# A change to a kernel

A Trainium2 kernel in Tile. Each change is traced through the code before it is run; then its result is given, and at the end why.

## The inputs

From the reference program:

~~~python
D_MODEL = 1024
BATCH = 1
SEQ = 128
DEPTH = 4
DEC_BATCH = 1
DEC_SEQ = 512
PAST_LEN = 128
GRID_W = 64
N_MIXERS = 4
N_REPEAT = DEPTH // N_MIXERS
HEAD_DIM = 64
N_HEADS = D_MODEL // HEAD_DIM
N_KV_HEADS = N_HEADS // 4
Q_BLOCK = 128
NA_WIN_ROWS = 8
NA_WIN_COLS = 16
NA_QCOLS = 16
NA_KCOLS = 32
SWA_WINDOW = 128
MLA_Q_LORA = 256
MLA_KV_LORA = 128
MLA_NOPE = 64
MLA_ROPE = 32
MLA_V = 64
FFN_HIDDEN = ((8 * D_MODEL + 3 * 256 - 1) // (3 * 256)) * 256
ROPE_THETA = 10000.0
EPS = 1e-6
NEG_INF = -1e30
kernel_name = 'hybrid_dit_prefix_context_step'
~~~

The reference program's inputs, by name, type and shape:

~~~text
x_prompt: float32 [1, 128, 1024]
x_sample: float32 [1, 512, 1024]
cache_na_k: float32 [1, 1, 128, 16, 64]
cache_na_v: float32 [1, 1, 128, 16, 64]
cache_swa_k: float32 [1, 1, 128, 4, 64]
cache_swa_v: float32 [1, 1, 128, 4, 64]
cache_mla_ckv: float32 [1, 1, 128, 128]
cache_mla_kpe: float32 [1, 1, 128, 32]
cache_gqa_k: float32 [1, 1, 128, 4, 64]
cache_gqa_v: float32 [1, 1, 128, 4, 64]
c: float32 [1, 1024]
c_ctx: float32 [1024]
norm1_g: float32 [4, 1024]
norm2_g: float32 [4, 1024]
w_mod: float32 [4, 1024, 6144]
b_mod: float32 [4, 6144]
na_w_qkv: float32 [1, 1024, 3072]
na_q_g: float32 [1, 64]
na_k_g: float32 [1, 64]
na_rpb: float32 [1, 16, 15, 31]
na_w_o: float32 [1, 1024, 1024]
swa_w_qkv: float32 [1, 1024, 1536]
swa_q_g: float32 [1, 64]
swa_k_g: float32 [1, 64]
swa_sink: float32 [1, 16]
swa_w_o: float32 [1, 1024, 1024]
mla_w_dq: float32 [1, 1024, 256]
mla_q_lora_g: float32 [1, 256]
mla_w_uq: float32 [1, 256, 1536]
mla_q_nope_g: float32 [1, 64]
mla_q_pe_g: float32 [1, 32]
mla_w_dkv: float32 [1, 1024, 160]
mla_kv_lora_g: float32 [1, 128]
mla_k_pe_g: float32 [1, 32]
mla_w_ukv: float32 [1, 128, 2048]
mla_k_nope_g: float32 [1, 64]
mla_w_o: float32 [1, 1024, 1024]
gqa_w_qkv: float32 [1, 1024, 1536]
gqa_q_g: float32 [1, 64]
gqa_k_g: float32 [1, 64]
gqa_w_o: float32 [1, 1024, 1024]
ffn_w_gate: float32 [4, 1024, 2816]
ffn_w_up: float32 [4, 1024, 2816]
ffn_w_down: float32 [4, 2816, 1024]
~~~

## The kernel

This version passes the check below. Parts that the changes do not touch are left out, as marked.

~~~python
import contextlib
import itertools
import numpy as np
import concourse.bass as bass
from concourse import mybir
F32 = mybir.dt.float32
F32R = mybir.dt.float32r
AF = mybir.ActivationFunctionType
ALU = mybir.AluOpType
AX = mybir.AxisListType
P = 128
D = 1024
ND = 8
NL = 512
NP = 128
T = 640
NTT = 5
DEPTH = 4
NH = 16
HD = 64
HID = 2816
NF = 22
EPS = 1e-6
NEG = -1e30
COLS = ((0, 320), (320, 640))
PERM64 = np.array([*range(0, 16), *range(32, 48), *range(16, 32), *range(48, 64)])
PERM32 = np.array([*range(0, 8), *range(16, 24), *range(8, 16), *range(24, 32)])
NAME = ("na", "swa", "mla", "gqa")
BLK = 512
SLOTS = 4
MORE = {"whi": 5, "wlo": 5, "sum": 4}
PAIRS = ((0, 3), (3, 6), (6, 9), (9, 11))
HALF = ND // 2
LAST, EDGE = 2, 2
MODW, BURST = 256, 4
LEADS = ((3, 2, 1), (3, 2, 1), None, (3.5, 2.25, 1))
AHEAD = 100
def _kp(w):
    n = w.shape[1]
    return w.reshape(-1, P, n).transpose(1, 0, 2)
def weight_plan():
    plan = []
    def add(key, k, n, fn):
        plan.append((key, k, n, fn))
    def head_cols(base, g, perm):
        return np.concatenate([base + (4 * g + i) * HD + perm for i in range(4)])
    def pick(name, cols):
        return lambda a: _kp(a[name][0])[:, :, cols]
    for L in range(DEPTH):
        if L == 2:
            def low(a):
                w = np.concatenate([a["mla_w_dq"][0], a["mla_w_dkv"][0]], axis=1)
                return _kp(w)[:, :, np.concatenate([np.arange(384), 384 + PERM32])]
# ... lines 54 to 60 left out
        else:
# ... lines 62 to 68 left out
            for g in range(4):
                if L or g:
                    add((L, "q", g), 8, 256, pick(name, head_cols(0, g, perm)))
                if L == 0 and g:
                    add((L, "k", g), 8, 256, pick(name, head_cols(1024, g, perm)))
                if L == 0:
                    add((L, "v", g), 8, 256, pick(name, 2048 + 256 * g + np.arange(256)))
        for d in range(ND):
            add((L, "wo", d), 8, P, pick(NAME[L] + "_w_o", np.arange(d * P, d * P + P)))
        for f in range(NF):
            for nm in ("gate", "up"):
                add((L, nm, f), 8, P,
                    lambda a, L=L, nm=nm, f=f: _kp(a["ffn_w_" + nm][L][:, f * P:(f + 1) * P]))
        for p, (i0, i1) in enumerate(PAIRS):
            for d in range(ND):
                rows = np.concatenate([np.arange(f * P, (f + 1) * P) for i in range(i0, i1) for f in (i, i + NF // 2)])
                add((L, "down", p, d), 2 * (i1 - i0), P,
                    lambda a, L=L, d=d, rows=rows: _kp(a["ffn_w_down"][L][rows, d * P:(d + 1) * P]))
    return plan
PLAN = weight_plan()
WIDX, NBLK = {}, 0
# ... lines 90 to 93 left out
COL = {"na_q": 0, "na_k": 1, "mla_qn": 2, "mla_kn": 3, "cq0": 4, "cq1": 5, "ckv": 6}
NCOL = 7
ROW_SPEC = [[("na_k_g", 64)],
# ... lines 97 to 100 left out
ROW, NROW = {}, [0]
# ... lines 102 to 106 left out
def rope_tables(half):
    quarter = half // 2
    inv = (np.float32(10000.0) ** (-np.arange(quarter, dtype=np.float32) / np.float32(quarter))).astype(np.float32)
    t = np.arange(NL)
    ang = np.concatenate([(t // 64).astype(np.float32)[:, None] * inv,
                          (t % 64).astype(np.float32)[:, None] * inv], axis=1)
    c = np.ones((T, half), np.float32)
    s = np.zeros((T, half), np.float32)
    c[:NL] = np.cos(ang)
    s[:NL] = np.sin(ang)
    tab = np.concatenate([c, c, -s, s], axis=1).astype(np.float32)
    return np.ascontiguousarray(tab.reshape(NTT, P, 4 * half).transpose(1, 0, 2))
# ... lines 119 to 132 left out
def swa_masks():
    q = np.arange(P)[:, None]
    k = np.arange(P)[None]
    left = np.where(k >= q, 0.0, NEG)
    right = np.where(k <= q, 0.0, NEG)
    z = np.zeros((P, P))
    return np.concatenate([z, left, z, right, z], axis=1).astype(np.float32)
def to_perm(a):
    return a.reshape(8, 8, 8, *a.shape[1:]).swapaxes(0, 1).reshape(a.shape)
def host_arrays(a):
# ... lines 143 to 152 left out
    def fm(x):
        return np.ascontiguousarray(x.T.reshape(ND, P, -1).transpose(1, 0, 2))
# ... lines 155 to 164 left out
    cols = [np.tile(a[n][0], 2) for n in ("na_q_g", "na_k_g", "mla_q_nope_g", "mla_k_nope_g")]
    cols += [a["mla_q_lora_g"][0, :P], a["mla_q_lora_g"][0, P:], a["mla_kv_lora_g"][0]]
    h["cols"] = np.ascontiguousarray(np.stack(cols, axis=1))
    for L in range(DEPTH):
# ... lines 169 to 189 left out
    def kdup(k, perm):
        kt = k[0, 0][:, :, perm].transpose(2, 1, 0)
        return np.ascontiguousarray(np.concatenate([kt, kt], axis=0))
# ... lines 193 to 202 left out
OUTS = {"y": (P, ND, T), "nk0": (P, 1024), "nv0": (P, 1024), "nk1": (P, 256), "nv1": (P, 256),
        "nckv": (P, 128), "nkpe": (P, 32), "nk3": (P, 256), "nv3": (P, 256)}
def host_results(r):
    y = r["y"].transpose(1, 0, 2).reshape(D, T).T
    inv64, inv32 = np.argsort(PERM64), np.argsort(PERM32)
    def heads(x, n, inv=None):
        x = x.reshape(P, n, HD)
        if inv is not None:
            x = x[:, :, inv]
        return np.ascontiguousarray(x[None, None])
    return (np.ascontiguousarray(y[NL:])[None], np.ascontiguousarray(y[:NL])[None],
            heads(r["nk0"], 16), heads(r["nv0"], 16), heads(r["nk1"], 4, inv64), heads(r["nv1"], 4),
            np.ascontiguousarray(r["nckv"][None, None]), np.ascontiguousarray(r["nkpe"][:, inv32][None, None]),
            heads(r["nk3"], 4, inv64), heads(r["nv3"], 4))
class Net:
    def __init__(self, nc, tc, a, o, depth=DEPTH):
        self.nc, self.tc, self.a, self.o, self.depth = nc, tc, a, o, depth
        self.flip, self.flop = 0, 0
        self.slots(None)
    def mm(self, out, lhsT, rhs, start, stop):
        self.nc.tensor.matmul(out, lhsT=lhsT, rhs=rhs, start=start, stop=stop, skip_group_check=True)
    def alt(self, out, in_, share=0.5):
        self.flip += share
        if self.flip >= 1:
            self.flip -= 1
            self.nc.scalar.copy(out, in_)
        else:
            self.nc.vector.tensor_copy(out, in_)
    def banks(self, kind):
        self.kind = {"ffn": {"big": (1, 6), "sm": (1, 2)}, "narrow": {"S": (1, 3), "tp": (1, 2), "sm": (1, 3)},
                     "wide": {"S": (2, 2), "tp": (1, 2), "sm": (1, 2)}}[kind]
        return self.tc.tile_pool(name=f"ps_{kind}", bufs=1, reuse_waits="tile", space=bass.MemoryType.PSUM)
    def ps(self, name="sm"):
        n, bufs = self.kind[name]
        return self.psum.tile([P, 512] if n == 1 else [P, 2, 512], F32, tag=name, name=name, bufs=bufs)
    def weights(self, key, part=None):
        i, k, n, per = WIDX[key]
        nc, out = self.nc, []
        for j, k0 in enumerate(range(0, k, per)):
            if part not in (None, j):
                continue
            w = (min(k0 + per, k) - k0) * n
            raw = self.slot("raw")
            nc.sync.dma_start(raw[:, :w], self.a["wall"][i + j, :, :w])
            self.flop += 0 if self.more else 1
            hi, lo = self.two(raw[:, :w], nc.gpsimd if self.flop >= 1 else nc.vector)
            self.flop -= self.flop >= 1
            out += [(hi[:, c:c + n], lo[:, c:c + n]) for c in range(0, w, n)]
        return out
    def two(self, raw, eng):
        hi, lo = (self.slot(n)[:, :raw.shape[1]] for n in ("whi", "wlo"))
        self.nc.scalar.copy(hi, raw)
        eng.tensor_tensor(lo, raw, hi.bitcast(F32), ALU.subtract)
        return hi, lo
    def slots(self, more):
        self.more = more
        self.free = {n: [f"{n}{i}" for i in range(SLOTS)] for n in ("raw", "whi", "wlo")}
        if more:
            for n, k in MORE.items():
                self.free[n] = self.free.get(n, []) + [f"{n}_{i}" for i in range(k)]
    def slot(self, name):
        tag = self.free[name].pop(0)
        self.free[name].append(tag)
        pool = self.more if "_" in tag else self.wp
        return pool.tile([P, BLK], F32 if name in ("raw", "sum") else F32R, tag=tag, name=name)
    def row(self, name):
        o, w = ROW[name]
        return self.rows[:, o:o + w]
    def load_rows(self, L, pool):
        self.rows = self.load("rows", [P, NROW[L]], self.a[f"rows{L}"], pool)
    def col(self, name):
        i = COL[name]
        return self.cols[:, i:i + 1]
    def run(self):
        nc, tc = self.nc, self.tc
        with tc.tile_pool(name="const", bufs=1, reuse_waits="tile") as self.cp, \
                tc.tile_pool(name="wp", bufs=1, reuse_waits="tile") as self.wp:
            self.constants()
            for L in range(self.depth):
                self.layer(L)
    def load(self, name, shape, src, pool=None, dt=F32):
        t = (pool or self.cp).tile(shape, dt, tag=name, name=name)
        self.nc.sync.dma_start(t, src)
        return t
    def constants(self):
        nc, a, cp = self.nc, self.a, self.cp
        cond = self.load("cond", [P, 2 * ND + 30], a["cond"])
        self.silu = nc.scalar.activation(cond, cond, AF.Silu)
        self.cond = cond
        self.x = cp.tile([P, ND, T], F32, tag="x", name="x")
        self.rstd = cp.tile([P, T], F32, tag="rstd", name="rstd")
        self.mods = {}
        self.mod_done = {}
        self.sq = {}
    def more_constants(self):
        nc, a, cp = self.nc, self.a, self.cp
        consts = self.load("consts", [P, 264], a["consts"])
        self.ident, self.ones, self.sel = consts[:, :P], consts[:, P:2 * P], consts[:, 2 * P:]
        self.bmod = self.load("bmod", [P, DEPTH, 48], a["bmod"])
        self.ng = self.load("ng", [P, DEPTH, 2, ND], a["ng"])
        self.cols = self.load("cols", [P, NCOL], a["cols"])
        self.eps = cp.tile([P, 1], F32, tag="eps", name="eps")
        nc.vector.memset(self.eps, EPS)
        nc.vector.tensor_scalar(self.col("na_q"), self.col("na_q"), HD ** -0.5, None, ALU.mult)
        nc.vector.scalar_tensor_tensor(self.col("mla_qn"), self.col("mla_qn"), 96 ** -0.5, self.col("mla_kn"),
                                       ALU.mult, ALU.mult)
    def mod_tiles(self, L):
        if L not in self.mods:
            self.mods[L] = (self.cp.tile([P, 48, 2], F32, tag="mod", name="mod", bufs=2),
                            self.cp.tile([P, 2, ND, 2], F32, tag="moda", name="moda", bufs=2))
        return self.mods[L]
    def mod_first(self, b, pool):
# ... lines 315 to 318 left out
        for k in range(ND):
            raw = pool.tile([P, 512], F32, tag="raw1", name="raw1", bufs=12)
# ... lines 321 to 323 left out
        ev = pool.tile([P, P], F32, tag="modev", name="modev", bufs=2)
# ... lines 325 to 327 left out
        def pick(x):
            return x.rearrange("p (s d) c -> p s d c", s=2)[:, :, 2 * b:2 * b + 2]
# ... lines 330 to 334 left out
    def mod_part(self, L, c0, pool):
# ... lines 336 to 347 left out
        ev = pool.tile([P, w], F32, tag="modev", name="modev")
# ... lines 349 to 351 left out
        for i in range(n):
            self.mm(tp[:, 8 * i:8 * i + 8], ev[:, i * P:(i + 1) * P], self.sel, True, True)
        for i in range(n):
            b = self.bmod[:, L, f0 + i:f0 + 4 * n:n].unsqueeze(2).to_broadcast([P, 4, 2])
            nc.vector.tensor_tensor(mod[:, f0 + i:f0 + 4 * n:n], tp[:, 8 * i:8 * i + 8].rearrange(
                "p (j c) -> p j c", j=4), b, ALU.add)
        for m, at in ((0, 8), (1, 32)):
            lo, hi = max(at, f0), min(at + ND, f0 + 4 * n)
            if lo < hi:
                g = self.ng[:, L, m, lo - at:hi - at].unsqueeze(2).to_broadcast([P, hi - lo, 2])
                nc.vector.scalar_tensor_tensor(moda[:, m, lo - at:hi - at], mod[:, lo:hi], 1.0, g, ALU.add, ALU.mult)
        yield
    def mod_load(self, pool):
        if self.mod_todo:
            L, c, k0 = self.mod_todo.pop(0)
            raws = []
            for k in range(k0, k0 + BURST):
                raws.append(pool.tile([P, 4 * MODW], F32, tag="rawm", name="rawm", bufs=BURST))
                self.nc.sync.dma_start(raws[-1], self.a["wmod"][L, k * P:(k + 1) * P, c:c + 4 * MODW])
            self.mod_raw.append(raws)
    def mod_parts(self, L, c0, c1, pool):
        self.mod_done[L] = c1
        cs = range(c0, c1, 4 * MODW)
        self.mod_todo, self.mod_raw = [(L, c, k0) for c in cs for k0 in range(0, ND, BURST)], []
        self.mod_load(pool)
        yield
        for c in cs:
            yield from self.mod_part(L, c, pool)
    def fill(self, n):
        for _ in range(n):
            while self.filler:
                try:
                    next(self.filler[0])
                    break
                except StopIteration:
                    self.filler.pop(0)
    def flush(self):
        while self.filler:
            self.fill(1)
    def mcol(self, L, i, d, c):
        return self.mods[L][0][:, 8 * i + d, c:c + 1]
    def stat(self, pool, d, halves=(0, 1), src=None):
        nc = self.nc
        c0, c1 = COLS[halves[0]][0], COLS[halves[-1]][1]
        if d not in self.sq:
            self.sq[d] = pool.tile([P, T], F32, tag="t", name="t", bufs=4)
        sq, acc = self.sq[d], self.sq[0]
        for s, s0, s1 in src or [(self.x[:, d, c0:c1], c0, c1)]:
            nc.scalar.activation(sq[:, s0:s1], s, AF.Square)
        if 0 < d < ND - 1:
            self.last = nc.vector.tensor_tensor(acc[:, c0:c1], acc[:, c0:c1], sq[:, c0:c1], ALU.add)
        elif d == ND - 1:
            out = [self.ps("big" if "big" in self.kind else "S")[:, :320] for _ in halves]
            for x, st, sp in ((acc, True, False), (sq, False, True)):
                for i, h in zip(halves, out):
                    self.mm(h, self.ones, x[:, COLS[i][0]:COLS[i][1]], st, sp)
            for i, h in zip(halves, out):
                r = self.rstd[:, COLS[i][0]:COLS[i][1]]
                if self.silu is None:
                    nc.scalar.activation(r, h, AF.Ln, bias=self.eps)
                else:
                    with self.tc.issue_after(self.silu.ins):
                        pre = nc.scalar.preload_act_table_set("natural_log_exp_and_others")
                    with self.tc.issue_after(pre.ins):
                        nc.scalar.activation(r, h, AF.Ln, bias=self.eps)
                    self.silu = None
                nc.scalar.activation(r, r, AF.Exp, scale=-0.5)
            if halves[-1]:
                self.sq = {}
    def new_act(self):
        hi = self.cp.tile([P, T], F32R, tag="hh", name="hh", bufs=ND)
        lo = self.cp.tile([P, T], F32R, tag="hl", name="hl", bufs=ND)
        return hi, lo
    def make_h(self, pool, L, n, ds=range(ND), src=None):
        nc = self.nc
        moda = self.mods[L][1]
        self.h = self.h if ds[0] else []
        for d in ds:
            hi, lo = self.new_act()
            u = pool.tile([P, T], F32, tag="u", name="u", bufs=2)
            for c, (c0, c1) in enumerate(((0, NL), (NL, T))):
                s = src[d] if src is not None and c == 0 else self.x[:, d, c0:c1]
                nc.vector.scalar_tensor_tensor(u[:, c0:c1], s, moda[:, n, d, c:c + 1], self.rstd[:, c0:c1],
                                               ALU.mult, ALU.mult)
            for c, (c0, c1) in enumerate(((0, NL), (NL, T))):
                nc.scalar.activation(hi[:, c0:c1], u[:, c0:c1], AF.Identity, bias=self.mcol(L, 3 * n, d, c))
            for c, (c0, c1) in enumerate(((0, NL), (NL, T))):
                nc.vector.scalar_tensor_tensor(lo[:, c0:c1], u[:, c0:c1], self.mcol(L, 3 * n, d, c),
                                               hi.bitcast(F32)[:, c0:c1], ALU.add, ALU.subtract)
            self.h.append((hi, lo))
    def mm3(self, out, x, w, start, stop):
        self.mm(out, x[0], w[0], start, False)
        self.mm(out, x[0], w[1], False, False)
        self.mm(out, x[1], w[0], False, stop)
    def proj_first(self, key, n, evac):
        acc = []
        while len(acc) < NTT:
            name = "S" if len(acc) < 3 else "tp"
            b = self.ps(name)
            acc += [b[:, :n]] if self.kind[name][0] == 1 else [b[:, i, :n] for i in range(2)]
        for k, w in enumerate(self.weights(key)):
            hh, hl = self.h[k]
            for t in range(NTT):
                ts = slice(t * P, (t + 1) * P)
                self.mm3(acc[t], (hh[:, ts], hl[:, ts]), w, k == 0, k == ND - 1)
        for t in range(NTT):
            evac(t, acc[t])
    def proj(self, key, n, evac):
        ws = self.weights(key)
        for t in range(NTT):
            ts = slice(t * P, (t + 1) * P)
            acc = self.ps()[:, :n]
            for k in range(ND):
                hh, hl = self.h[k]
                self.mm3(acc, (hh[:, ts], hl[:, ts]), ws[k], k == 0, k == ND - 1)
            evac(t, acc)
            yield
    def feat(self, halves, ws, acts, L, i, d):
        n = len(ws)
        for k, ((wh, wl), (ah, al)) in enumerate(zip(ws, acts)):
            for w, x, st, sp in ((wh, ah, k == 0, False), (wh, al, False, False), (wl, ah, False, k == n - 1)):
                for b, bank in halves.items():
                    self.mm(bank, w, x[:, COLS[b][0]:COLS[b][1]], st, sp)
        self.residual(L, i, d, halves)
    def halves_first(self, weights, acts, L, i, n, after, step=None):
        def one(bs, d, w):
            self.feat({b: self.ps("big")[:, :320] for b in bs}, w, acts, L, i, d)
            after(bs, d)
        for d in range(ND - n):
            one((0, 1), d, weights(d))
        ws = {d: weights(d) for d in range(ND - n, ND)}
        for b in range(2):
            for d, w in ws.items():
                one((b,), d, w)
                if b and step:
                    step(d)
        for d in range(ND - n if step else 0):
            step(d)
    def residual(self, L, i, d, halves):
        for b, p0, p1, c in ((0, 0, 320, 0), (1, 0, 192, 0), (1, 192, 320, 1)):
            if b in halves:
                xs = self.x[:, d, b * 320 + p0:b * 320 + p1]
                self.last = self.nc.vector.scalar_tensor_tensor(xs, halves[b][:, p0:p1], self.mcol(L, i, d, c), xs,
                                                                ALU.mult, ALU.add)
    def sub(self, eng, out, a, b):
        return eng.tensor_tensor(out, a, b, ALU.subtract)
    def scaled(self, pool, L, halves, d, raws):
        nc = self.nc
        if d not in raws:
            raws[d] = pool.tile([P, T], F32, tag="a", name="raw", bufs=12)
        c0, c1 = COLS[halves[0]][0], COLS[halves[-1]][1]
        for c, (s0, s1) in enumerate(((0, NL), (NL, T))):
            s0, s1 = max(s0, c0), min(s1, c1)
            if s0 < s1:
                y, x, g = raws[d][:, s0:s1], self.x[:, d, s0:s1], self.mods[L][1][:, 1, d, c:c + 1]
                if len(halves) == 2:
                    nc.gpsimd.tensor_scalar(y, x, g, None, ALU.mult)
                else:
                    nc.scalar.activation(y, x, AF.Copy, scale=g)
    def make_b(self, pool, L, B, raws):
        nc = self.nc
        lo, hi = slice(0, 320), slice(320, T)
        t3 = [pool.tile([P, 2, 320], F32, tag="a", name="raw", bufs=12) for _ in range(HALF // 2)]
        slots = [self.new_act() for _ in range(ND)]
        for tag, w in (("c", T), ("d", 320)):
            slots += [[pool.tile([P, w], F32R, tag=x + tag, name=x, bufs=HALF) for x in ("hh", "hl")] for _ in range(HALF)]
        shift = self.mods[L][0][:, 24:24 + ND]
        more = pool.tile([P, ND + HALF], F32, tag="more", name="more")
        self.sub(nc.gpsimd, more[:, :ND], shift[:, :, 1], shift[:, :, 0])
        self.sub(nc.gpsimd, more[:, ND:], shift[:, HALF:, 0], shift[:, :HALF, 0])
        done = []
        def two(name, slot, c, x, bias=None, eng=nc.vector):
            h, l = (y[:, c] for y in slots[slot])
            if bias is None:
                nc.scalar.copy(h, x)
                done.append(self.sub(eng, l, x, h.bitcast(F32)))
            else:
                nc.scalar.activation(h, x, AF.Identity, bias=bias)
                done.append(eng.scalar_tensor_tensor(l, x, bias, h.bitcast(F32), ALU.add, ALU.subtract))
            B.setdefault(name, []).append((h, l))
        def raw(d, c):
            with contextlib.ExitStack() as st:
                if len(done) >= 2:
                    st.enter_context(self.tc.issue_after(done[-2].ins))
                nc.vector.tensor_tensor(raws[d][:, c], raws[d][:, c], self.rstd[:, c], ALU.mult)
        for d in range(ND):
            raw(d, lo)
            two(("11", "21")[d // HALF], d, lo, raws[d][:, lo], shift[:, d, 0:1])
            yield
        for i in range(HALF):
            for d in (i, i + HALF):
                raw(d, hi)
                p, m = raws[d][:, NL:], more[:, d:d + 1]
                nc.scalar.activation(p, p, AF.Identity, bias=m)
            a, b, t = raws[i], raws[i + HALF], t3[i // 2][:, i % 2]
            self.sub(nc.vector, t, b[:, hi], a[:, hi])
            self.sub(nc.gpsimd, a[:, hi], a[:, hi], a[:, lo])
            two("T1", i, hi, a[:, hi])
        for i in range(HALF):
            a, b, t = raws[i], raws[i + HALF], t3[i // 2][:, i % 2]
            nc.vector.tensor_tensor(a[:, lo], t, a[:, lo], ALU.add)
            two("T2", ND + i, lo, a[:, lo], shift[:, i + HALF, 0:1])
            self.sub(nc.gpsimd, b[:, lo], b[:, lo], a[:, lo])
        for i in range(HALF):
            two("T3", ND + i, hi, t3[i // 2][:, i % 2], more[:, ND + i:ND + i + 1])
        for i in range(HALF):
            two("T4", ND + HALF + i, lo, raws[i + HALF][:, lo], eng=nc.gpsimd)
        for i in range(HALF):
            two("22", i + HALF, hi, raws[i + HALF][:, hi], shift[:, i + HALF, 0:1])
        yield
    def make_a(self, L, name, i):
# ... lines 563 to 574 left out
    def block(self, out, A, B, start, stop, eng=None):
        h, l = self.two(A, eng or self.nc.vector)
        for k, (xh, xl) in enumerate(B):
            c = slice(k * P, (k + 1) * P)
            self.mm(out, h[:, c], xh, start and k == 0, False)
            self.mm(out, h[:, c], xl, False, False)
            self.mm(out, l[:, c], xh, False, stop and k == len(B) - 1)
    def gate_up(self, fp, L, name, i, B, pair):
        nc = self.nc
        up = name == "up"
        A = self.make_a(L, name, i)
        eng = nc.vector if i else nc.gpsimd
        a, b, d = (self.ps("big")[:, :320] for _ in range(3))
        t = fp.tile([P, 3, 320], F32, tag="sv", name="sv", bufs=2)
        s1, v1, v2 = (t[:, m] for m in range(3))
        if not up:
            pair.extend(fp.tile([P, T], F32, tag="t", name="y", bufs=4) for _ in range(2))
        def add(out, x, y):
            nc.vector.tensor_tensor(out, x, y, ALU.add)
        def result(r, c, src, v=None):
            y = pair[r][:, 320 * c:320 * c + 320]
            if not up:
                if v is not None:
                    add(y, src, v)
                self.silu = nc.scalar.activation(y, src if v is None else y, AF.Silu)
            elif v is None:
                nc.vector.tensor_tensor(y, y, src, ALU.mult)
            else:
                add(v, src, v)
                nc.gpsimd.tensor_tensor(y, y, v, ALU.mult)
# ... lines 605 to 624 left out
        if up:
            for r in (1, 0):
                hi, lo = (fp.tile([P, T], F32R, tag="a", name=n, bufs=12) for n in ("ah", "al"))
# ... lines 628 to 631 left out
    def layer(self, L):
        nc, tc, a = self.nc, self.tc, self.a
        self.filler = []
        self.o_act = []
        with self.banks("narrow" if L < 2 else "wide") as self.psum:
            with tc.tile_pool(name=f"norm{L}", bufs=1, reuse_waits="tile") as sp:
                if L == 0:
                    self.first_norm(sp)
                else:
                    self.make_h(sp, L, 0)
            (Na, Swa, Mla, Gqa3)[L](self, L).run()
        with self.banks("ffn") as self.psum:
            self.rest(L)
    def first_norm(self, pool):
        nc, a = self.nc, self.a
        xperm = pool.tile([P, ND, NL], F32, tag="xperm", name="xperm")
        nc.sync.dma_start(self.x[:, :, NL:], a["x"][:, :, NL:])
        for d in range(0, ND, 2):
            nc.sync.dma_start(xperm[:, d:d + 2], a["xperm"][:, d:d + 2])
        self.more_constants()
        for d in range(ND):
            self.stat(pool, d, src=[(xperm[:, d], 0, NL), (self.x[:, d, NL:], NL, T)])
        for b in range(4):
            self.mod_first(b, pool)
            self.make_h(pool, 0, 0, range(2 * b, 2 * b + 2), [xperm[:, d] for d in range(ND)])
    def out_part(self, L, part):
        for d in range(ND):
            ws = self.weights((L, "wo", d), part)
            for b in range(2):
                self.feat({b: self.ps()[:, :320]}, ws, self.o_act[4 * part:4 * part + 4], L, 2, d)
                yield
    def rest(self, L):
        nc, tc, a = self.nc, self.tc, self.a
        with tc.tile_pool(name=f"ffn{L}", bufs=1, reuse_waits="tile") as fp:
            self.slots(fp)
            todo = 0
            if L + 1 < self.depth:
                c0 = self.mod_done.get(L + 1, 0)
                todo = (6144 - c0) // (4 * MODW) * (ND // BURST) + 1 - 2 * EDGE
                self.filler = [self.mod_parts(L + 1, c0, 6144, fp)]
            B, raws = {}, {}
            B_steps = self.make_b(fp, L, B, raws)
            def after_wo(b, d):
                self.stat(fp, d, b)
                self.scaled(fp, L, b, d, raws)
            def first_half(d):
                with tc.issue_after(self.last.ins):
                    next(B_steps)
            self.halves_first(lambda d: self.weights((L, "wo", d), 1), self.o_act[4:], L, 2, LAST,
                              after_wo, first_half)
            self.fill(EDGE)
            done = 0
            pairs = [[] for _ in range(NF // 2)]
            mats = [(n, i) for i in range(NF // 2) for n in ("gate", "up")]
            gens = {}
            def ahead(m):
                n, i = mats[m]
                gens[m] = self.gate_up(fp, L, n, i, B, pairs[i])
                next(gens[m])
            ahead(0)
            ahead(1)
            next(gens[0])
            next(gens[1])
            next(B_steps)
            for part, (i0, i1) in enumerate(PAIRS):
                if part:
                    ahead(2 * i0)
                for m in range(2 * i0, 2 * i1):
                    if m > 1:
                        next(gens[m])
                    next(gens[m])
                    if 0 < m < 2 * i1 - 1:
                        ahead(m + 1)
                    next(gens[m])
                    while done < todo * (m + 1) // len(mats):
                        self.fill(1)
                        done += 1
                acts = [x for p in pairs[i0:i1] for x in p]
                if part < len(PAIRS) - 1:
                    for d in range(ND):
                        ws = self.weights((L, "down", part, d))
                        self.feat({b: self.ps("big")[:, :320] for b in range(2)}, ws, acts, L, 5, d)
                else:
                    def after(b, d):
                        if L + 1 < self.depth:
                            self.stat(fp, d, b)
                        elif b[-1]:
                            nc.scalar.dma_start(self.o["y"][:, d], self.x[:, d])
                    self.halves_first(lambda d: self.weights((L, "down", part, d)), acts, L, 5, LAST, after)
            self.flush()
            self.slots(None)
class Attn:
    def __init__(self, net, L):
        self.net, self.L, self.nc = net, L, net.nc
        self.o, self.V, self.hd = {}, {}, {}
        self.sink = None
        self.jobs, self.events = [], {}
        self.fast = True
    def run(self):
        with self.net.tc.tile_pool(name=f"attn{self.L}", bufs=1, reuse_waits="tile") as self.ap:
            self.net.load_rows(self.L, self.ap)
            self.body()
    def job(self, gen, n, t0, t1):
        self.jobs.append([gen, n, t0, t1, 0])
    def at(self, t, fn, *args):
        self.events.setdefault(t, []).append((fn, args))
    def tick(self, t):
        for job in list(self.jobs):
            gen, n, t0, t1, _ = job
            while job in self.jobs and (t >= t1 or job[4] < n * (t - t0) / (t1 - t0)):
                job[4] += 1
                try:
                    next(gen)
                except StopIteration:
                    self.jobs.remove(job)
        for fn, args in self.events.pop(t, ()):
            fn(*args)
    def now(self, *gens):
        for g in gens:
            for _ in g:
                pass
    def units(self):
        self.fast = False
        for u in range(16):
            self.half_pair(u // 4, u // 2 % 2, u % 2)
        self.tick(16)
    def tile(self, shape, tag, bufs=1, dt=F32):
        return self.ap.tile(shape, dt, tag=tag, name=tag, bufs=bufs)
    def rms(self, ss, width, eps=None):
        nc = self.nc
        shape = list(ss.shape)
        t = self.tile([P, 3, 24], "rms", 2)
# ... lines 764 to 779 left out
    def ssq(self, src, groups):
        nc = self.nc
        n = src.shape[1]
        sq = self.tile([P, n], "sqh", 2)
        if self.fast:
            nc.scalar.activation(sq, src, AF.Square)
        else:
            nc.gpsimd.tensor_tensor(sq, src, src, ALU.mult)
        for out, c0, nh, w in groups:
            nc.vector.tensor_reduce(out, sq[:, c0:c0 + nh * w].rearrange("p (h e) -> p h e", h=nh), axis=AX.X,
                                    op=ALU.add)
    def times(self, x, s, nh, w, eng=None):
        n = x.shape[1]
        x4 = x.rearrange("p t (h e) -> p t h e", h=nh)
        (eng or self.nc.vector).tensor_tensor(x4, x4, s.unsqueeze(3).to_broadcast([P, n, nh, w]), ALU.mult)
    def rope_tab(self, tab, g, gx, half, scale, out):
        nc = self.nc
        n2 = 2 * half
        gs = self.tile([P, 2 * n2], "gs")
        nc.vector.tensor_scalar(gs[:, :n2], self.net.row(g), scale, None, ALU.mult)
        nc.vector.tensor_scalar(gs[:, n2:], self.net.row(gx), scale, None, ALU.mult)
        nc.vector.tensor_tensor(out, tab, gs.unsqueeze(1).to_broadcast([P, NTT, 2 * n2]), ALU.mult)
        return out[:, :, :n2], out[:, :, n2:]
    def rope(self, x, nh, half, tab):
        nc = self.nc
        A, B = tab
        w = 2 * half
        t2 = self.tile([P, NTT, nh * w], "ropet")
# ... lines 808 to 819 left out
    def stack(self, dst, rows, src, gain=None):
        r = slice(rows, rows + 64)
        self.split(dst[0:64], dst[64:128], src[r], None if gain is None else gain[r])
    def split(self, hi, lo, src, gain=None):
        nc = self.nc
        if gain is None:
            nc.scalar.copy(hi, src)
            nc.vector.tensor_tensor(lo, src, hi.bitcast(F32), ALU.subtract)
        else:
            nc.scalar.activation(hi, src, AF.Copy, scale=gain)
            nc.vector.scalar_tensor_tensor(lo, src, gain, hi.bitcast(F32), ALU.mult, ALU.subtract)
    def double(self, t, r, o):
        self.nc.sync.dma_start(t[o].bitcast(F32), t[r].bitcast(F32))
    def tr(self, out, in_):
        self.nc.tensor.transpose(out, in_, self.net.ident)
    def trs(self, x, c, n):
        out = self.tile([P, self.tiles * P], "trs", 2)[:, :n * P]
        for t0 in range(0, n, 4):
            t1 = min(t0 + 4, n)
            tp = self.net.ps("tp")
            for t in range(t0, t1):
                self.tr(tp[:, (t - t0) * P:(t - t0 + 1) * P], x[:, t, c])
            self.net.alt(out[:, t0 * P:t1 * P], tp[:, :(t1 - t0) * P])
        return out
    def softmax(self, s, w, bias=None, sink=None):
        nc = self.nc
        st = self.tile([P, 4], "st", 8)
        nm, den, rd, es = st[:, 0:1], st[:, 1:2], st[:, 2:3], st[:, 3:4]
        p = self.tile([P, w], "p", self.pbufs)
# ... lines 849 to 851 left out
        else:
# ... lines 853 to 855 left out
            nc.scalar.activation(p, p, AF.Exp, bias=nm, scale=-1.0, accum_out=den)
        if sink is not None:
            nc.scalar.activation(es, sink[0], AF.Exp, bias=nm)
            nc.vector.tensor_tensor(den, den, es, ALU.add)
# ... lines 860 to 862 left out
    def pv(self, out, lists):
        n = len(lists[0])
        for i in range(n):
            for e in range(2):
                v, pt, c = lists[e][i]
                o = out[64 * e:64 * e + 64]
                if len(pt.shape) == 3:
                    o = o.rearrange("p (a b) -> p a b", a=2)
                else:
                    o = o[:, c:c + pt.shape[1]]
                self.net.mm(o, v, pt, i == 0, i == n - 1)
    def prompt(self, h0, n, scores, values):
# ... lines 875 to 880 left out
        st = self.tile([P, 4, 4], "stp", 2)
        nm, den, rd, es = (st[:, i, :n] for i in range(4))
        nc.vector.tensor_reduce(nm, s.rearrange("p (a b) -> p a b", a=n), axis=AX.X, op=ALU.max, negate=True)
        sink = self.sink
        if sink is not None:
            nc.vector.tensor_tensor(nm, nm, sink[1][:, h0:h0 + n], ALU.min)
        p = self.tile([P, w], "pp")
        for i in range(n):
            nc.scalar.activation(p[:, i * P:(i + 1) * P], s[:, i * P:(i + 1) * P], AF.Exp, bias=nm[:, i:i + 1],
                                 accum_out=den[:, i:i + 1])
        if sink is not None:
            nc.vector.tensor_tensor(es, nm, sink[0][:, h0:h0 + n], ALU.add)
            nc.scalar.activation(es, es, AF.Exp)
# ... lines 894 to 901 left out
        pt = self.tile([P, w], "ptp")
# ... lines 903 to 909 left out
    def half_pair(self, g, pr, hf):
        net = self.net
        u = 4 * g + 2 * pr + hf
        vals = self.blocks(g, pr, hf, u)
        with net.tc.high_priority(offset=AHEAD):
            o = net.ps()[:, :256]
            self.pv(o, vals)
            self.put_o(self.o_tile(2 * g + pr), o, hf)
        if hf == 1:
            self.prompt_group(g, pr)
    def put_o(self, dst, o, hf):
        self.put(dst, slice(hf * 256, (hf + 1) * 256), o)
    def o_tile(self, pair):
        if pair not in self.o:
            if pair >= self.direct:
                self.o[pair] = self.net.new_act()
            elif self.L == 0:
                if not self.o:
                    self.opr = self.tile([P, self.direct, P], "opr")
                self.o[pair] = (self.net.x[:, pair, :NL], self.opr[:, pair])
            else:
                self.o[pair] = self.tile([P, T], "o", self.direct)
        return self.o[pair]
    def put(self, dst, c, src, view=lambda x: x):
        if isinstance(dst, tuple) and dst[0].dtype == F32R:
            hi, lo = (view(x[:, c]) for x in dst)
            self.split(hi, lo, src)
        elif isinstance(dst, tuple):
            self.net.alt(view(dst[0][:, c] if c.stop <= NL else dst[1]), src)
        else:
            self.net.alt(view(dst[:, c]), src)
    def o_split(self, pair):
        o = self.o[pair]
        hi, lo = self.net.new_act()
        if isinstance(o, tuple):
            self.split(hi[:, :NL], lo[:, :NL], o[0])
            self.split(hi[:, NL:], lo[:, NL:], o[1])
        else:
            self.split(hi, lo, o)
        self.o[pair] = (hi, lo)
    def acts(self, n):
        for p in range(len(self.net.o_act), n):
            if p < self.direct:
                self.o_split(p)
                yield
            self.net.o_act.append(self.o[p])
class Full(Attn):
    def blocks(self, g, pr, hf, u):
        net = self.net
        pt = self.tile([P, 20 * P], "pt", 2)
# ... lines 960 to 977 left out
class Mha:
    pbufs, direct, tiles = 4, 5, NTT
    def body(self):
        net, L = self.net, self.L
# ... lines 982 to 1002 left out
    def new_raw(self):
        return self.tile([P, NTT, 256], "qs", self.rawbufs)
    def proj_raw(self, u, g):
        x = self.new_raw()
        self.raw[u, g] = x
        yield from self.net.proj((self.L, u, g), 256, lambda t, acc: self.net.alt(x[:, t], acc))
    def norm_heads(self, x):
        ss = self.tile([P, NTT, 4], "ss", 3)
        for t in range(NTT):
            self.ssq(x[:, t], [(ss[:, t], 0, 4, 64)])
            yield
        self.rms(ss, HD)
        yield
        self.times(x, ss, 4, 64)
        yield
    def prep_q_pair(self, g, pr, gain):
        tl = self.trs(self.raw["q", g], slice(pr * P, (pr + 1) * P), NTT)
        for e in range(2):
            q = self.tile([P, T], "q", 4, F32R)
            yield
            self.stack(q, 64 * e, tl, gain)
            self.hd[4 * g + 2 * pr + e] = q
        yield
    def score(self, out, q, kh, kl):
        self.net.mm(out, q, kh, True, False)
        self.net.mm(out, q, kl, False, True)
    def prompt_group(self, g, pr):
        i0 = 2 * pr
        self.prompt(4 * g + i0, 2, lambda e, out: self.score(out, self.hd[4 * g + i0 + e][:, NL:],
                                                             *self.kp(g, i0 + e)),
                    lambda e: self.val(g, i0 + e, 5))
class Na(Mha, Attn):
    rawbufs, nsteps, pg, pp = 4, 15, 14, 5
    win = ((0, (0, 1)), (64, (6, 7)), (192, (7, 8)), (256, (2, 3)))
    def setup(self):
        self.Vs, self.K = {}, {}
    def load_x(self):
        for d in range(ND):
            self.nc.sync.dma_start(self.net.x[:, d, :NL], self.net.a["x"][:, d, :NL])
    def start(self):
        net, nc = self.net, self.nc
        q, k = self.new_raw(), self.new_raw()
        self.raw["q", 0], self.raw["k", 0] = q, k
        def evac(t, acc):
            nc.scalar.copy(q[:, t], acc[:, :256])
            nc.vector.tensor_copy(k[:, t], acc[:, 256:512])
        net.proj_first((0, "A"), 512, evac)
        for _ in self.proj_v(0):
            pass
    def next_products(self, g):
        return [self.proj_raw("q", g), self.proj_raw("k", g), self.proj_v(g)]
    def proj_v(self, g):
        nc, net = self.nc, self.net
        V = self.tile([P, 6, 256], "v", 2)
        self.V[g] = V
        nc.sync.dma_start(V[:, 4], net.a["cv0"][:, g * 256:(g + 1) * 256])
        yield from net.proj((0, "v", g), 256, lambda t, acc: net.alt(V[:, t if t < 4 else 5], acc))
        nc.scalar.dma_start(net.o["nv0"][:, g * 256:(g + 1) * 256], V[:, 5])
        vs = self.tile([P, 3, 256], "vs", 2)
        nc.scalar.copy(vs[0:64], V[64:128, 0:3])
        nc.vector.tensor_copy(vs[64:128], V[0:64, 1:4])
        self.Vs[g] = vs
    def val(self, g, i, s):
        c = slice(i * HD, (i + 1) * HD)
        return self.V[g][:, s, c] if s < 6 else self.Vs[g][:, s - 6, c]
    def prep_group(self, g):
        nc, net = self.nc, self.net
        q, k = self.raw["q", g], self.raw["k", g]
        yield from self.norm_heads(q)
        yield from self.norm_heads(k)
        ko = self.tile([P, 256], "kout")
        gr = net.row("na_k_g").unsqueeze(1).to_broadcast([P, 4, 64])
        nc.gpsimd.tensor_tensor(ko.rearrange("p (h e) -> p h e", h=4), k[:, 4].rearrange("p (h e) -> p h e", h=4), gr,
                                ALU.mult)
        nc.scalar.dma_start(net.o["nk0"][:, g * 256:(g + 1) * 256], ko)
    def kp(self, g, i):
        k = self.K[4 * g + i][0]
        return k[:, 0, NL:T], k[:, 1, NL:T]
    def prep_pair(self, g, pr):
# ... lines 1082 to 1084 left out
        for e in range(2):
            h = 4 * g + 2 * pr + e
            k = self.tile([P, 2, 768], "k", 4, F32R)
            r, o = slice(64 * e, 64 * e + 64), slice(64 - 64 * e, 128 - 64 * e)
            craw = self.tile([P, P], "craw", 2)
# ... lines 1090 to 1093 left out
            bias = self.tile([P, 3, 384], "bias", 2)
# ... lines 1095 to 1097 left out
    def blocks(self, g, pr, hf, u):
        net = self.net
        pt = self.tile([P, 2, 3, 256], "pt", 2)
# ... lines 1101 to 1117 left out
    def values(self, g, pr, e, hf, pt):
        i = 2 * pr + e
        out = [(self.val(g, i, 4), pt[:, 2], 0)]
        for jj in range(2):
            for u in range(2):
                out.append((self.val(g, i, self.win[2 * hf + jj][1][u]), pt[:, u, jj * P:(jj + 1) * P], jj * P))
        return out
    def put_o(self, dst, o, hf):
        def view(x):
            return x.rearrange("p (r c l) -> p c r l", r=8, c=8)[:, 4 * hf:4 * hf + 4]
        self.put(dst, slice(0, NL), o.rearrange("p (c r l) -> p c r l", c=4, r=8), view)
class Gqa(Mha):
    rawbufs, nsteps, pg, pp = 3, 5, 10, 3
    def setup(self):
        net, nc, L = self.net, self.nc, self.L
        rt = self.tile([P, NTT, 128], "ropet")
        nc.sync.dma_start(rt, net.a["rope64"])
        nm = NAME[L]
        self.ktab = self.rope_tab(rt, nm + "_k_g", nm + "_k_gx", 32, 1.0, self.new_raw()[:, :, :128])
        self.qtab = self.rope_tab(rt, nm + "_q_g", nm + "_q_gx", 32, HD ** -0.5, self.tile([P, NTT, 128], "qtab"))
    def start(self):
        net, nc, L = self.net, self.nc, self.L
        k, V = self.tile([P, NTT, 256], "ktok"), self.tile([P, 6, 256], "v")
        def evac(t, acc):
            nc.scalar.copy(k[:, t], acc[:, :256])
            nc.vector.tensor_copy(V[:, t if t < 4 else 5], acc[:, 256:512])
# ... lines 1144 to 1152 left out
    def next_products(self, g):
        return [self.proj_raw("q", g)]
    def val(self, g, i, s):
        return self.Vall[:, s, g * HD:(g + 1) * HD]
    def prep_group(self, g):
# ... lines 1158 to 1163 left out
        k = self.tile([P, 2, 768], "k", 2, F32R)
        c = slice((g // 2) * P, (g // 2) * P + P)
        r, o = slice(64 * e, 64 * e + 64), slice(64 - 64 * e, 128 - 64 * e)
        craw = self.tile([P, P], "craw")
# ... lines 1168 to 1176 left out
    def kp(self, g, i):
        return self.kg[g][:, 0, T:], self.kg[g][:, 1, T:]
    def prep_pair(self, g, pr):
        yield from self.prep_q_pair(g, pr, None)
class Swa(Gqa, Attn):
    def setup(self):
        super().setup()
        net = self.net
        r = net.row("swa_sink")
        neg = self.tile([P, 16], "nsink")
        self.nc.vector.tensor_scalar(neg, r, -1.0, None, ALU.mult)
        self.sink = (r, neg)
        self.mask = net.load("swamask", [P, 5 * P], net.a["swamask"], self.ap)
    def blocks(self, g, pr, hf, u):
        net, k = self.net, self.kg[g]
        pt = self.tile([P, 2, 4, 256], "pt", 2)
# ... lines 1193 to 1216 left out
    def values(self, g, pr, e, hf, pt):
        v = lambda s: self.val(g, 0, s)
        if hf == 0:
            return [(v(4), pt[:, 0], 0), (v(0), pt[:, 1], 0), (v(1), pt[:, 2], 0), (v(2), pt[:, 3, P:], P)]
        return [(v(4), pt[:, 3], 0), (v(1), pt[:, 0, :P], 0), (v(2), pt[:, 1], 0), (v(3), pt[:, 2], 0)]
class Gqa3(Gqa, Full):
    def scores(self, h, out, j, k0, k1):
        k = self.kg[h // 4]
        self.score(out, self.hd[h][:, j * P:(j + 1) * P], k[:, 0, k0:k1], k[:, 1, k0:k1])
class Mla(Full):
    pbufs, direct, tiles = 4, 0, 6
    def body(self):
        pool, net = self.ap, self.net
        self.kpe = self.tile([P, 768], "kpe", 1, F32R)
        self.cc = self.tile([P, 2, P], "ckvc", 1, F32R)
        self.qtab_tile = self.tile([P, NTT, 64], "qtab")
        self.eps = self.tile([P, 12], "eps")
        self.sv = self.tile([P, NTT], "sv")
        with net.tc.tile_pool(name="low", bufs=1, reuse_waits="tile") as self.ap:
            self.low_rank()
        with net.tc.tile_pool(name="heads", bufs=1, reuse_waits="tile") as self.ap:
            self.Q, self.ktok = {}, {}
            self.now(self.products_q(0), self.products_k(0))
            for g in range(4):
                self.job(self.prep_pair(g, 1), 6, 4 * g, 4 * g + 0.75)
                if g < 3:
# ... lines 1243 to 1246 left out
                    self.job(self.prep_pair(g + 1, 0), 6, 4 * g + 2.75, 4 * g + 3.5)
            self.at(10, lambda: self.now(self.acts(4)))
            self.job(net.out_part(2, 0), 16, 10, 16)
            self.first_group()
# ... lines 1251 to 1253 left out
    def low_rank(self):
        net, nc, a = self.net, self.nc, self.net.a
        rt = net.load("rope32", [P, NTT, 64], a["rope32"], self.ap)
        self.ktab = self.rope_tab(rt, "mla_k_pe_g", "mla_k_pe_gx", 16, 1.0, self.tile([P, NTT, 64], "ktab"))
        self.qtab = self.rope_tab(rt, "mla_q_pe_g", "mla_q_pe_gx", 16, 96 ** -0.5, self.qtab_tile)
        low = self.tile([P, NTT, 416], "low")
        net.proj_first((2, "A"), 416, lambda t, acc: net.alt(low[:, t], acc))
        self.cq = [self.low_t(low, i * P, f"cq{i}") for i in range(2)]
        self.ckv = self.low_t(low, 256, "ckv")
        craw = net.load("craw", [P, P], a["ckvT"], self.ap)
        self.split(self.cc[:, 0], self.cc[:, 1], craw)
        ss = self.tile([P, 3, NTT], "ss3")
# ... lines 1266 to 1276 left out
        kv = self.tile([P, P], "kvout")
# ... lines 1278 to 1285 left out
        kp4 = self.tile([P, NTT, P], "kp4")
        nc.vector.tensor_copy(kp4.rearrange("p t (a b) -> p t a b", a=4),
                              kpe.unsqueeze(2).to_broadcast([P, NTT, 4, 32]))
        raw = self.tile([P, 768], "kper")
# ... lines 1290 to 1296 left out
    def low_t(self, low, c, gain):
        hi, lo = self.net.new_act()
        for t0, t1 in ((0, 4), (4, 5)):
            tp = self.net.ps("tp")[:, :(t1 - t0) * P]
            for t in range(t0, t1):
                self.tr(tp[:, (t - t0) * P:(t - t0 + 1) * P], low[:, t, c:c + P])
            self.split(hi[:, t0 * P:t1 * P], lo[:, t0 * P:t1 * P], tp, self.net.col(gain))
        return hi, lo
    def acc(self, g, i):
        b = self.net.ps(("sm", "S", "tp")[i % 3] if g == 0 else "sm")
        return b[:, 0] if len(b.shape) == 3 else b
    def products_q(self, g):
        net = self.net
        q = self.tile([P, NTT, 384], "qs", 2)
        ws = net.weights((2, "uq", g))
        for t in range(NTT):
            ts = slice(t * P, (t + 1) * P)
            acc = self.acc(g, t)[:, :384]
            for i in range(2):
                net.mm3(acc, (self.cq[i][0][:, ts], self.cq[i][1][:, ts]), ws[i], i == 0, i == 1)
            net.alt(q[:, t], acc)
            yield
        self.Q[g] = q
    def products_k(self, g):
        net, nc = self.net, self.nc
        k = self.tile([P, 6, 256], "ktok")
        V = self.tile([P, 6, 256], "v", 2)
        ws = net.weights((2, "ukv", g))
        for t in range(6):
            acc = self.acc(g, t + 5)
# ... lines 1327 to 1339 left out
    def val(self, g, i, s):
        return self.V[g][:, s, i * HD:(i + 1) * HD]
    def prep_group(self, g):
        net, nc = self.net, self.nc
        q, k = self.Q[g], self.ktok[g]
        ss = self.tile([P, 2, NTT, 4], "ss", 2)
# ... lines 1346 to 1348 left out
        sk = self.tile([P, 6, 4], "sk", 2)
# ... lines 1350 to 1364 left out
        pe = self.tile([P, 2, T], "pes", 1, F32R)
# ... lines 1366 to 1368 left out
    def first_group(self):
        net, nc = self.net, self.nc
        q, k = self.Q[0], self.ktok[0]
        ss, sk = self.tile([P, 2, NTT, 4], "ss", 2), self.tile([P, 6, 4], "sk", 2)
# ... lines 1373 to 1378 left out
        for e in range(2):
            x = self.tile([P, T], "qn", 3, F32R)
# ... lines 1381 to 1385 left out
        pe2 = self.tile([P, NTT, P], "pe2")
# ... lines 1387 to 1394 left out
        for e in range(2):
            z = self.tile([P, T], "qpe", 2, F32R)
# ... lines 1397 to 1399 left out
        for e in range(2):
            r, o = slice(64 * e, 64 * e + 64), slice(64 - 64 * e, 128 - 64 * e)
            y = self.tile([P, 2, 768], "k", 2, F32R)
# ... lines 1403 to 1411 left out
        self.pe = self.tile([P, 2, T], "pes", 1, F32R)
        self.split(self.pe[:, 0], self.pe[:, 1], self.trs(q, slice(256, 384), NTT))
    def spread(self, dst, src):
        for b in range(4):
            self.nc.sync.dma_start(dst[32 * b:32 * b + 32].bitcast(F32), src[:, b // 2].bitcast(F32))
    def prep_pair(self, g, pr):
# ... lines 1418 to 1422 left out
        for e in range(2):
            x = self.tile([P, T], "qn", 3, F32R)
            self.stack(x, 64 * e, tl, net.col("mla_qn"))
            z = self.tile([P, T], "qpe", 2, F32R)
# ... lines 1427 to 1432 left out
        for e in range(2):
            r, o = slice(64 * e, 64 * e + 64), slice(64 - 64 * e, 128 - 64 * e)
            y = self.tile([P, 2, 768], "k", 2, F32R)
# ... lines 1436 to 1439 left out
    def score(self, out, q, k, qpe, kpe):
        net = self.net
        net.mm(out, q, k[:, 0], True, False)
        net.mm(out, q, k[:, 1], False, False)
        net.mm(out, qpe, kpe, False, True)
    def scores(self, h, out, j, k0, k1):
        q, k, qpe = self.hd[h]
        c = slice(j * P, (j + 1) * P)
        self.score(out, q[:, c], k[:, :, k0:k1], qpe[:, c], self.kpe[:, k0:k1])
    def prompt_group(self, g, pr):
        def scores(e, out):
            q, k, qpe = self.hd[4 * g + 2 * pr + e]
            self.score(out, q[:, NL:], k[:, :, T:], qpe[:, NL:], self.kpe[:, T:])
        self.prompt(4 * g + 2 * pr, 2, scores, lambda e: self.val(g, 2 * pr + e, 5))
def build(h, depth=DEPTH):
    import concourse.bacc as bacc
    import concourse.tile as tile
    nc = bacc.Bacc("TRN2", target_bir_lowering=False, num_devices=1, dynamic_dma_scratch_size=1024)
    a = {k: nc.dram_tensor("in_" + k, v.shape, F32, kind="ExternalInput").ap() for k, v in h.items()}
    o = {k: nc.dram_tensor("out_" + k, s, F32, kind="ExternalOutput").ap() for k, s in OUTS.items()}
    with tile.TileContext(nc, schedule_with_timeline_sim=True) as tc:
        Net(nc, tc, a, o, depth).run()
    return nc
def kernel(**inputs):
    from concourse.bass_utils import run_bass_kernel_spmd
    h = host_arrays({k: np.asarray(v) for k, v in inputs.items()})
    nc = build(h)
    r = run_bass_kernel_spmd(nc, [{"in_" + k: v for k, v in h.items()}], core_ids=[0])
    got = r.results[0]
    return host_results({k: np.asarray(got["out_" + k]) for k in OUTS})
~~~

## The check

Each version is built for the chip and then run in the instruction-level simulator with its race detector on. The run must end, and the outputs must be finite and agree with the reference within bounds. A version can fail by a data race, a semaphore race, a deadlock, NaN or inf, wrong values, a read of memory that it has not written, or a refusal by the build. The simulator fills memory that was never written with NaN and refuses most reads of bytes that still belong to an earlier tile. Tile gives a tile its slot at its first write; tiles of one tag take their slots in the order in which the code first writes them, while other ready work may be reordered; a deadlock over slots is found when the kernel is built.

## Change 1, to the kernel above

~~~diff
--- before.py
+++ after.py
@@ -677,7 +677,7 @@
             def first_half(d):
                 with tc.issue_after(self.last.ins):
                     next(B_steps)
-            self.halves_first(lambda d: self.weights((L, "wo", d), 1), self.o_act[4:], L, 2, LAST,
+            self.halves_first(lambda d: self.weights((L, "wo", d), 1), self.o_act[4:], L, 2, ND,
                               after_wo, first_half)
             self.fill(EDGE)
             done = 0
~~~

### Trace

1. The diff has one hunk. In `rest`, the argument `n` of the wo-projection call to `halves_first` goes from `LAST` (2) to `ND` (8). It touches the weight tags raw/whi/wlo, PSUM tag "big" (6 buffers in "ffn"), tag "t" (`sq`, bufs=4), tag "a" (`raws`, 12), tags "hh"/"hl" (8 each), and the order of the `B_steps` calls. The down call keeps `LAST`.

2. The loops, before: `for d in range(ND - n)` ran d=0..5 with both halves, then b=0 ran d=6,7 and b=1 ran d=6,7. After: the first loop is `range(0)`, b=0 runs d=0..7, then b=1 runs d=0..7. The step calls are 8 inside b=1 and `range(0)` afterwards, so 8 in total against the former 2+6. `first_half(d)` ignores `d` apart from calling `next(B_steps)`, so the generator count is unchanged.

3. Weights: do eight held weights fit? `weights((L,"wo",d),1)` loads part 1 of 8 k-blocks of 128 columns, 4 blocks in a 512-wide slot, so one raw, one whi and one wlo per d. whi and wlo have 4+5=9 tags each, and 8 are held. raw has 4 tags, but its readers are only the scalar copy and the subtract in `two`, so it cycles. This closes.

4. rstd: does the first step read `rstd[:, 0:320]` before it is written? The b=0, d=7 call of `stat` writes it, ahead of any step. `raws[d]` for the low half is written by `scaled` in b=0. `pool.tile(... tag="a", bufs=12)` serves 8 raws plus 2 `t3` tiles, which makes 10. Values and the "a" space close.

5. hh/hl: `slots = [self.new_act() for _ in range(ND)]` gives eight new tiles in 8 buffers. `o_act[4:]` is read by the wo matmuls until b=1, d=7. Step 4 in b=1 first writes new tile 4, which needs one of those slots, while matmuls d=5..7 still come in code order. Does anything those matmuls need wait for that tile? They need whi/wlo (held), `o_act` and a "big" bank, and the residuals do not read B. The `issue_after` edges go from B instructions to the residual, not back. As other ready work may be reordered, this place alone shows no cycle.

6. Tag "t": `if d not in self.sq: self.sq[d] = pool.tile([P, T], F32, tag="t", name="t", bufs=4)`. The dictionary is cleared only by `if halves[-1]: self.sq = {}` in the d=7 branch, so b=0 never clears it. How many `sq` tiles are live across the two halves? Before, sq[1]..sq[5] were finished with both halves at once, and only sq[0], sq[6] and sq[7] spanned the split: three of 4 buffers. Now b=0 creates sq[0]..sq[7], and b=1 accesses each again through `nc.scalar.activation(sq[:, s0:s1], s, AF.Square)` on columns 320:640. Eight tiles span the split in four buffers.

7. First trips: b=0, d=0,1,2,3 take the four slots. At b=0, d=4 the first write of sq[4] needs a slot. The earliest possible release is that of sq[1], sq[2] or sq[3], after its b=1 square and the add into `acc`; sq[0] lasts until the final sums.

8. Can the b=1 work for d=1 be reordered ahead, so that sq[1] frees? Its square reads `x[:,1,320:640]` after the b=1 residual, which reads a "big" tile written by the b=1, d=1 matmuls. In code order, before any b=1 "big" tile, the b=0, d=7 `stat` takes `self.ps("big" ...)` and first writes it with `self.mm(h, self.ones, x[...])`, x being `acc`. Tiles of one tag are first written in code order, so the b=1, d=1 bank follows that one.

9. That statistics matmul reads `acc[:, 0:320]`, which needs the adds for d=1..6, among them `acc += sq[4]`. So sq[4] waits for the release of one of sq[1..3], that release waits for a b=1 "big" tile, that tile is ordered after the b=0 statistics tile, and the statistics tile waits for sq[4]. The six "big" buffers do not break this, because the block is order and data, not bank count. The cycle closes on itself at L=0 already, since `rest(0)` always runs this call.

10. Remaining place: the down call still passes `LAST`, so its `sq` use stays at three spanning tiles. Its code is never reached in a useful state.

11. Weighing: weights, rstd, raws and step counts hold, and hh/hl gives waits without a proven cycle. The "t" tag makes a slot cycle on every schedule that respects tag order. Nothing shown lets a data race or a wrong value arise first. The forecast is a deadlock over slots, found when the kernel is built.

Verdict before the run: it deadlocks (chance of passing: 4 in 100).

### Result

The version deadlocked.

~~~text
DeadlockException: Deadlock detected!
Tile raw_5235 (needed by I-5236, InstDMACopy from kernel.py::568) is waiting for a slot of tag 'raw1' of pool 'wp' (bufs=1); all of that tag's slots are held by raw_5197.
Tile raw_5239 (needed by I-5240, InstDMACopy from kernel.py::568) is waiting for a slot of tag 'raw3' of pool 'wp' (bufs=1); all of that tag's slots are held by raw_5201.
Tile t_4878 (needed by I-4879, InstActivation from kernel.py::400) is waiting for a slot of tag 't' (without tag= or offset=, a tile's tag is its name) of pool 'ffn0' (bufs=4); all of that tag's slots are held by t_4803, t_4821, t_4840, t_4859.
Tile whi_5429 (needed by I-5431, InstTensorCopy from kernel.py::254) is waiting for a slot of tag 'whi_2' of pool 'ffn0' (bufs=1); all of that tag's slots are held by whi_4779.
Tile whi_5377 (needed by I-5379, InstTensorCopy from kernel.py::254) is waiting for a slot of tag 'whi3' of pool 'wp' (bufs=1); all of that tag's slots are held by whi_4761.
Tile whi_5270 (needed by I-5272, InstTensorCopy from kernel.py::254) is waiting for a slot of tag 'whi1' of pool 'wp' (bufs=1); all of that tag's slots are held by whi_4749.
Tile whi_5393 (needed by I-5395, InstTensorCopy from kernel.py::254) is waiting for a slot of tag 'whi_0' of pool 'ffn0' (bufs=1); all of that tag's slots are held by whi_4767.
Tile whi_5410 (needed by I-5412, InstTensorCopy from kernel.py::254) is waiting for a slot of tag 'whi_1' of pool 'ffn0' (bufs=1); all of that tag's slots are held by whi_4773.
Tile raw_5514 (needed by I-5515, InstDMACopy from kernel.py::568) is waiting for a slot of tag 'raw0' of pool 'wp' (bufs=1); all of that tag's slots are held by raw_5233.
Tile whi_5447 (needed by I-5449, InstTensorCopy from kernel.py::254) is waiting for a slot of tag 'whi_3' of pool 'ffn0' (bufs=1); all of that tag's slots are held by whi_4785.
[cut]
~~~

## Why change 1 failed

Another version passed the same check. Against the failing version:

~~~diff
--- before.py
+++ after.py
@@ -393,7 +393,7 @@
     def stat(self, pool, d, halves=(0, 1), src=None):
         nc = self.nc
         c0, c1 = COLS[halves[0]][0], COLS[halves[-1]][1]
-        if d not in self.sq:
+        if d or 0 not in self.sq:
             self.sq[d] = pool.tile([P, T], F32, tag="t", name="t", bufs=4)
         sq, acc = self.sq[d], self.sq[0]
         for s, s0, s1 in src or [(self.x[:, d, c0:c1], c0, c1)]:
@@ -483,9 +483,9 @@
         for b in range(2):
             for d, w in ws.items():
                 one((b,), d, w)
-                if b and step:
+                if b and step and d >= HALF:
                     step(d)
-        for d in range(ND - n if step else 0):
+        for d in range(HALF if step else 0):
             step(d)
     def residual(self, L, i, d, halves):
         for b, p0, p1, c in ((0, 0, 320, 0), (1, 0, 192, 0), (1, 192, 320, 1)):
~~~

The message names `t_4878` waiting for tag 't' of `ffn0` (bufs=4), with `t_4803`, `t_4821`, `t_4840` and `t_4859` holding every slot. These are sq[4] waiting behind sq[0] to sq[3] in the b=0 pass.

With `n` = `ND`, `halves_first` runs d=0..7 for b=0 and only then for b=1. `if d not in self.sq` keeps each tile for the second half, and `self.sq = {}` runs only when `halves[-1]` is 1. Eight tiles must therefore outlive the first half in four slots.

sq[1] frees only after its b=1 square and add. These need a b=1 "big" bank, which is ordered after the b=0, d=7 statistics bank. That bank's matmul reads `acc`, which needs sq[4], so the cycle closes. The held `whi` and `raw` tiles in the message are likely consequences, since eight wo weights wait for b=1.

With `LAST` = 2, only sq[0], sq[6] and sq[7] spanned the halves. The repair's `if d or 0 not in self.sq` gives every d above 0 a fresh tile per half, so only sq[0] spans them. That removes this cycle. The repair also changes `halves_first`: four B steps now run in the b=1 pass, at d=4..7, and the other four after it, so new hh/hl tile 4 is first written after the last wo matmul in code order. The run does not show whether that second hunk was needed. The deciding rule comes from the code and the message, together with the stated rule that tiles of one tag are first written in code order.

On a chip. The build stops while the instructions are being ordered, so no program exists and nothing reaches a chip.

The trace in hindsight. The forecast was right, and by the true cause. Step 6 decided it by counting eight spanning tiles against bufs=4. Steps 7 to 9 closed the cycle, and the message confirms the waiter, the four holders and pool `ffn0`. One detail of step 5 is false: the `issue_after` edge goes to `self.last`, which is the residual only for d=0 and d=7, because for d=1..6 `stat` overwrites it with the add into `acc`. The edges still point backwards in code order, so the conclusion is unchanged. The recount agrees: nine whi tags with eight held, ten tiles of tag "a", three spanning tiles before the change, and eight step calls. Step 5's doubt, that new hh/hl tiles wait for `o_act[4:]`, is not settled, because the message as printed names no such tag and is cut. The trace named no second fault.

To carry over. When a change splits more iterations of a two-pass loop, count for each tag the tiles kept from the first pass to the second against its bufs, and check whether their release needs a later tile of another tag that is ordered behind the waiting work.
